# A change to a kernel

A Trainium2 kernel in raw Bass. Each change is traced through the code before it is run; then its result is given, and at the end why.

## The inputs

From the reference program:

~~~python
D_MODEL = 1024
BATCH = 1
SEQ = 512
DEPTH = 2
CTX_LEN = 256
GRID_W = 64
HEAD_DIM = 64
N_HEADS_A = 8
N_KV_A = 2
N_HEADS_B = 8
N_KV_B = 2
WINDOW = 128
BLOCK = 128
D_FF = -(-8 * D_MODEL // (3 * 256)) * 256
ROPE_THETA = 10000.0
NORM_EPS = 1e-6
NEG_INF = -1e30
Q_A = N_HEADS_A * HEAD_DIM
KV_A = N_KV_A * HEAD_DIM
Q_B = N_HEADS_B * HEAD_DIM
KV_B = N_KV_B * HEAD_DIM
IN_SIZES = (Q_A, KV_A, KV_A, Q_B, KV_B, KV_B, D_MODEL, D_MODEL)
IN_COLS = Q_A + 2 * KV_A + Q_B + 2 * KV_B + 2 * D_MODEL
ROPE_BASE = 10000.0
RW_HEADS = 4
RW_HEAD_DIM = 64
RW_DIM = RW_HEADS * RW_HEAD_DIM
RW_DECAY_RANK = 32
RW_A_RANK = 32
RW_V_RANK = 32
RW_GATE_RANK = 64
RW_GN_EPS = 64e-5
RW_IN = 3 * RW_DIM + RW_DECAY_RANK + RW_A_RANK + RW_GATE_RANK
RET_HEADS = 4
RET_HEAD_DIM = 64
RET_DIM = RET_HEADS * RET_HEAD_DIM
RET_CHUNK = 128
RET_IN = 4 * RET_DIM
MLA_HEADS = 8
MLA_NOPE = 64
MLA_ROPE = 32
MLA_V = 64
MLA_Q_RANK = 384
MLA_KV_RANK = 256
MLA_DIM = MLA_HEADS * MLA_V
ATTN_BLOCK = 128
def setup_inputs(seed=0):
    out = dict(first_inputs(seed))
    for name, value in second_inputs(seed + 1).items():
        if name != "x":
            out[name + "_2"] = value
    return out
def setup_inputs(seed=0):
    import zlib
    import numpy as np
    out = dict(_drawn_inputs(seed))
    spreads = {}
    factors = {'b_ada': 2.802,
     'norm1_g': 8.0,
     'norm2_g': 4.044,
     'q_norm_g': 8.0,
     'k_norm_g': 8.0,
     'sink_a': 8.0,
     'rw_w2_2': 3.706,
     'rw_a0_2': 3.879,
     'rw_k_k_2': 3.875,
     'rw_gn_w_2': 2.873,
     'rw_gn_b_2': 8.0,
     'rw_v0_2': 200.0,
     'mla_q_norm_2': 7.486,
     'mla_kv_norm_2': 4.463,
     'rw_v1_2': 8.0,
     'rw_v2_2': 8.0}
    for name, (base, spread) in spreads.items():
        noise = np.random.default_rng([zlib.crc32(name.encode()), seed]).standard_normal(out[name].shape)
        drawn = base * np.exp(spread * noise) if base else spread * noise
        out[name] = jnp.asarray(drawn.astype(out[name].dtype))
    for name, factor in factors.items():
        out[name] = (out[name] * factor).astype(out[name].dtype)
    return out
~~~

## The kernel

This version passes the check below. Parts that the changes do not touch are left out, as marked.

~~~python
from contextlib import ExitStack
import numpy as np
import concourse.bass as bass
from concourse import mybir
F32 = mybir.dt.float32
F32R = mybir.dt.float32r
I32 = mybir.dt.int32
ALU = mybir.AluOpType
ACT = mybir.ActivationFunctionType
AX_X = mybir.AxisListType.X
P = 128
D = 1024
KD = D // P
S = 512
C = 256
T = S + C
DEPTH = 2
HD = 64
HEADS = 8
# ... lines 20 to 22 left out
KF = DFF // P
EPS = 1e-6
NEG = -1e30
BANK = 512
# ... lines 27 to 29 left out
Z_KA, Z_VA, Z_KB, Z_VB, Z_QA, Z_QB, Z_GA, Z_GB = 0, 1, 2, 3, 4, 8, 12, 20
# ... lines 31 to 36 left out
Q_RANK, KV_RANK, NOPE, ROPE = 384, 256, 64, 32
# ... lines 38 to 53 left out
    at = 0
    for row, m in parts:
# ... lines 56 to 60 left out
def weight_stream(a):
# ... lines 62 to 70 left out
        out.append(np.stack([gate, up], axis=1).reshape(-1, P, UNIT))
        out.append(col_units(a["w_ffn_down"][l]))
    for l in range(DEPTH):
# ... lines 74 to 85 left out
        kv = a["mla_w_kv_up_2"][l].reshape(KV_RANK, HEADS, 2, HD)
        for part in range(2):
# ... lines 88 to 91 left out
        out.append(np.stack([gate, up], axis=1).reshape(-1, P, UNIT))
# ... lines 93 to 123 left out
def constants():
    i = np.arange(P)
    same = (i[:, None] // HD) == (i[None, :] // HD)
    before = i[:, None] < i[None, :]
    upto = i[:, None] <= i[None, :]
    c = {"ident": np.eye(P), "mean_all": np.full((P, P), 1.0 / D), "mean_head": same / HD, "sum_head": same * 1.0}
    c["rot1"] = rotation([(64 * h + 32 * x + f, 64 * h + 32 * x + 16 + f)
                          for h in range(2) for x in range(2) for f in range(16)])
    inv = (THETA ** (-np.arange(0, 32, 2, dtype=np.float32) / 32)).astype(np.float32)
    tok = np.arange(S)
    pos = np.stack([tok // GRID_W, tok % GRID_W]).astype(np.float32)
# ... lines 135 to 142 stand in the diff
    same = (i[:, None] // CHUNK) == (i[None, :] // CHUNK)
    before = i[:, None] < i[None, :]
    c = {}
# ... lines 146 to 150 left out
    c["inv_mla"] = np.where((i >= NOPE) & (i < NOPE + ROPE), mla[i % 16], 0.0)[:, None]
# ... lines 152 to 165 left out
def pack(parts):
    at, where, rows = 0, {}, []
    for name, m in parts.items():
        where[name] = (at, m.shape[1])
        at += m.shape[1]
        rows.append(np.asarray(m, np.float32))
    return np.ascontiguousarray(np.concatenate(rows, axis=1)), where
class Count:
    def __init__(self, sem):
        self.sem, self.base = sem, 0
    def at(self, n):
        return self.base + n
class Chain:
    def __init__(self, sem):
        self.sem, self.base, self.step, self.loop = sem, 0, 0, None
    def link(self, engine, ins):
        self.step += 1
        ins.then_inc(self.sem, 1)
        value = self.base + self.step
        engine.wait_ge(self.sem, value if self.loop is None else self.loop + value)
    def enter(self, i, per):
        self.base, self.step = self.base + self.step, 0
# ... lines 188 to 190 left out
        self.base, self.step, self.loop = self.base + times * self.per, 0, None
class Gemm:
    def __init__(self, tiles, body, units, parts, segs):
        self.tiles, self.body, self.units, self.parts, self.segs = tiles, body, units, parts, segs
        self.turns = (tiles - 2) // body if (tiles - 2) // body >= 2 else 0
def for_tiles(engine, g, emit, chain=None, links=0):
# ... lines 197 to 206 left out
def build(nc, dram, where, where1, where2, n_units):
    with ExitStack() as ctx:
# ... lines 209 to 213 left out
        def at(name, shape, offset=None, dt=F32):
            if offset is None:
                offset = place["end"]
                place["end"] += -(-4 * int(np.prod(shape[1:])) // 32) * 32
            return nc.alloc_sbuf_tensor_at(name, shape, dt, offset=offset, align_bytes=32), offset
        ring, _ = at("ring", [P, RING, UNIT])
        xL, _ = at("xL", [P, KD, S])
        xC, _ = at("xC", [P, KD, C])
        hL, h_at = at("hL", [P, KD, S])
        hC, _ = at("hC", [P, KD, C])
        low, _ = at("low", [P, KD * T], h_at, F32R)
        high, high_at = at("high", [P, KD * T], None, F32R)
        arena, arena_at = at("arena", [P, Z_TILES * T])
        arena_r, _ = at("arena_r", [P, Z_TILES * T], arena_at, F32R)
        small, _ = at("small", [P, sum(n for _, n in where.values())])
        const, _ = at("const", [P, sum(n for _, n in where1.values())])
        mod, _ = at("mod", [P, 48, 2])
        gain, _ = at("gain", [P, 2, KD, 2])
# ... lines 232 to 238 stand in the diff
        rstd, _ = at("rstd", [P, 2, T])
        vtok, _ = at("vtok", [P, T // P, 2 * P])
        w_high, _ = at("w_high", [P, SPLIT, UNIT], work_at, F32R)
# ... lines 242 to 244 left out
        ada_high, _ = at("ada_high", [P, ADA_SPLIT, UNIT], h_at, F32R)
        ada_low, _ = at("ada_low", [P, ADA_SPLIT, UNIT], high_at, F32R)
        state, _ = at("state", [P, 2, P], high_at)
        inverses, _ = at("inverses", [P, 2, 2, 2, 2, P], high_at + 4 * 2 * P)
        ps = ctx.enter_context(nc.psum_tensor("ps", [P, 8 * BANK], F32))
# ... lines 250 to 269 left out
        chain_v, chain_s, chain_g = chain("chain_v"), chain("chain_s"), chain("chain_g")
# ... lines 271 to 273 left out
        def col(name, n=0, w=1):
            at, _ = where[name]
            return small[:, at + n:at + n + w]
        def con(name):
            at, n = where1[name]
            return const[:, at:at + n]
        def bank(n, w=BANK):
            return ps[:, n * BANK:n * BANK + w]
        stream = {"used": 0, "sent": 0, "split": 0}
        def load_units(sync, upto):
            first, upto = stream["sent"], min(upto, n_units)
# ... lines 285 to 300 left out
        def wait_unit(pe, u, turns=0, i=None):
            value = 16 * (u // RING + 1)
            pe.wait_ge(landed[u % RING].sem, value if i is None else i * (16 * turns) + value)
        def split_unit(act, dve, v, c, i, turns, w_high=w_high, w_low=w_low, SPLIT=SPLIT):
            slot, place = (stream["split"] + c) % SPLIT, (stream["used"] + c) % RING
            if act:
# ... lines 307 to 309 left out
                act.activation(w_high[:, slot, :], ring[:, place, :], ACT.Copy).then_inc(unit_high.sem, 1)
# ... lines 311 to 314 left out
        def split_first(act, dve, gemms):
            tiles = gemms[0].split
# ... lines 317 to 334 left out
        def gemm_tensor(pe, g):
            assert not g.turns or (g.body * g.units) % RING == 0
            def emit(t, c, i):
# ... lines 338 to 342 left out
                for p, part in enumerate(g.parts):
                    for n, (unit, kt, k) in enumerate(part):
                        v = g.first + c * g.units + unit
                        if v not in seen:
                            seen.add(v)
                            pe.wait_ge(unit_free.sem, t * g.units + (stream["used"] + g.first + unit + 1))
# ... lines 349 to 362 left out
        def wait_tile(engine, g, t):
            engine.wait_ge(split_used.sem, t * g.units + (stream["split"] + g.first + g.units))
# ... lines 365 to 374 left out
        def sum_squares(pool, total):
            for t in range(1, KD):
# ... lines 377 to 379 left out
                pool.tensor_tensor(tmp[:, 1, 0:total], tmp[:, 1, 0:total], tmp[:, 0, 0:total],
                                   ALU.add).then_inc(squares_sum.sem, 1)
# ... lines 382 to 395 left out
        def split_hidden(both):
            spans = [arena_r[:, n:n + S] for n in range(KF * T if both else KF * S, (Z_TILES * T if both else CONST2) - S + 1, S)]
            spans += [high[:, n:n + S] for n in range(0, KD * T, S)]
            after = max(0, KF - len(spans))
# ... lines 400 to 409 left out
        with nc.Block() as block:
            @block.sync
            def _(sync):
                sync.dma_start(small[:, :], dram["small"]).then_inc(params_in.sem, 16)
                sync.dma_start(const[:, :], dram["const1"]).then_inc(params_in.sem, 16)
                sync.dma_start(csil[:, :, :], dram["cond"]).then_inc(params_in.sem, 16)
                load_units(sync, RING)
                sync.dma_start(xL[:, :, :], dram["x"]).then_inc(tokens_in.sem, 16)
                sync.dma_start(xC[:, :, :], dram["ctx"]).then_inc(tokens_in.sem, 16)
                sync.wait_ge(params_in.sem, 48)
            @block.vector
            def _(dve):
                dve.memset(eps[:, 0:1], EPS).then_inc(left_v.sem, 1)
                dve.memset(eps[:, 1:2], 64e-5).then_inc(left_v.sem, 1)
                dve.wait_ge(high_ready.sem, 1)
                dve.tensor_tensor(cond[:, :, 2:4], csil[:, :, :], cond[:, :, 0:2].bitcast(F32), ALU.subtract)
            @block.scalar
            def _(act):
                act.wait_ge(params_in.sem, 48)
                act.activation(csil[:, :, :], csil[:, :, :], ACT.Silu).then_inc(left_s.sem, 1)
                act.wait_ge(left_s.sem, 1)
                act.activation(cond[:, :, 0:2], csil[:, :, :], ACT.Copy).then_inc(high_ready.sem, 1)
        left_v.base, left_s.base, high_ready.base, params_in.base = 2, 1, 1, 48
# ... lines 433 to 464 left out
                def _(sync):
                    load_units(sync, stream["used"] + total + RING)
# ... lines 467 to 487 left out
                def _(act):
                    splits(act, None)
                if l == 0:
                    @block.gpsimd
                    def _(pool):
                        sum_squares(pool, T)
# ... lines 494 to 523 left out
                def _(pe):
                    pe.matmul(bank(0), con("mean_all"), tmp[:, 1, 0:S], start=True, stop=True).then_inc(pe_ready.sem, 1)
                @block.scalar
                def _(act):
                    act.wait_ge(pe_ready.sem, pe_ready.at(1))
                    act.activation(rstd[:, 0, 0:S], bank(0), ACT.Abs_reciprocal_sqrt, bias=eps[:, 0:1]).then_inc(act_ready.sem, 1)
                    for t in range(KD if again else 0):
                        act.wait_ge(vec_ready.sem, vec_ready.at(t + 1))
                        squares(act, t, stream_segs(False))
                @block.vector
                def _(dve):
                    dve.wait_ge(act_ready.sem, act_ready.at(1))
                    inverse_root(dve, rstd[:, 0, 0:S], bank(0), EPS, rstd[:, 1, 0:S])
                    for k in range(KD):
                        dve.scalar_tensor_tensor(xL[:, k, :], xL[:, k, :], gain_of(k), rstd[:, 0, 0:S],
                                                 ALU.mult, ALU.mult).then_inc(vec_ready.sem, 1)
                if again:
                    @block.gpsimd
                    def _(pool):
                        sum_squares(pool, S)
# ... lines 544 to 548 left out
        class Norm:
# ... lines 550 to 558 left out
            def scalar(self, act, gemms):
                act.wait_ge(pe_ready.sem, pe_ready.at(1))
                act.activation(tmp[:, 0, 0:self.total], self.mean, ACT.Abs_reciprocal_sqrt,
                               bias=eps[:, 0:1]).then_inc(act_ready.sem, 1)
# ... lines 563 to 574 left out
            def maker(self, k):
                before = sum(p <= k for p in self.pools)
# ... lines 577 to 615 left out
        def project(gemms, evict, normed=None, beside=None):
            total = sum(g.tiles * g.units for g in gemms)
            first = 0
# ... lines 619 to 623 left out
                def _(sync):
                    if beside:
                        beside.sync(sync)
                    load_units(sync, stream["used"] + total + RING)
                saved = left_v.base, left_s.base
                @block.tensor
                def _(pe):
                    if normed:
                        normed.tensor(pe)
                    for g in gemms:
                        gemm_tensor(pe, g)
                        finish_gemm(g)
                left_v.base, left_s.base = saved
                @block.vector
                def _(dve):
                    if normed:
                        normed.vector(dve, gemms)
                    else:
                        split_first(None, dve, gemms)
                    for g in gemms:
                        def emit(t, c, i):
                            split_ahead(None, dve, g, t, c, i)
                            evict.vector(dve, g, t, c)
                        for_tiles(dve, g, emit, chain_v, evict.links)
                        finish_gemm(g)
# ... lines 649 to 667 left out
                    def _(pool):
                        if normed:
                            normed.gpsimd(pool)
                        if beside:
                            beside.gpsimd(pool)
                if evict.sums:
                    @block.gpsimd
                    def _(pool):
                        sum_squares(pool, T if len(gemms[0].segs) == 2 else S)
# ... lines 677 to 684 left out
        class ToZ:
# ... lines 686 to 690 left out
            def scalar(self, act, g, t, c):
                if g.on_scalar:
                    wait_tile(act, g, t)
                    act.activation(z[:, bass.ds(t + g.z0, 1), S:T].rearrange("p a t -> p (a t)"),
                                   bank(4 * (c % 2) + 1, C), ACT.Copy).then_inc(left_s.sem, 1)
# ... lines 696 to 703 left out
        def heads_norm_rope(l):
# ... lines 705 to 707 left out
            turned = [Z_KA] + [Z_QA + j for j in range(4)] + [Z_KB] + [Z_QB + j for j in range(4)]
            per = 3
            with nc.Block() as block:
                @block.tensor
                def _(pe):
# ... lines 713 to 719 left out
                    for m, (tile, g, a, b) in enumerate(normed):
# ... lines 721 to 728 left out
                        for c in range(per * m, min(per * m + per, len(copies))):
# ... lines 730 to 732 left out
                            pe.transpose(bank(6 + c % 2, P), z[:, (Z_VA, Z_VB)[v], n * P:n * P + P],
                                         con("ident")).then_inc(values_in.sem, 1)
# ... lines 735 to 738 left out
                def _(act):
                    def square(m):
# ... lines 741 to 743 left out
                        act.activation(work[:, m % 2, a:b], z[:, tile, a:b], ACT.Square).then_inc(act_ready.sem, 1)
                    square(0)
                    square(1)
                    for m, (tile, g, a, b) in enumerate(normed):
# ... lines 748 to 751 left out
                        act.activation(rstd[:, m % 2, a:b], ps[:, at:at + b - a], ACT.Abs_reciprocal_sqrt,
                                       bias=eps[:, 0:1]).then_inc(act_second.sem, 1)
                        if m + 2 < len(normed):
                            square(m + 2)
                        for c in range(per * m, min(per * m + per, len(copies))):
                            v, n = copies[c]
                            act.wait_ge(values_in.sem, values_in.at(c + 1))
                            act.activation(vtok[:, n, v * P:v * P + P], bank(6 + c % 2, P), ACT.Copy).then_inc(left_s.sem, 1)
# ... lines 760 to 765 stand in the diff
                            dve.wait_ge(act_second.sem, act_second.at(m + 1))
                            at = 2 * (m % 2) * BANK
                            inverse_root(dve, rstd[:, m % 2, a:b], ps[:, at:at + b - a], EPS, newton[:, a:b])
                            dve.scalar_tensor_tensor(z[:, tile, a:b], z[:, tile, a:b], col(f"{g}{l}"), rstd[:, m % 2, a:b],
# ... lines 770 to 773 left out
                        dve.tensor_tensor(tmp[:, m % 2, 0:S], bank(4 + m % 2), con("sin1"), ALU.mult).then_inc(left_v.sem, 1)
                @block.gpsimd
                def _(pool):
                    for m, tile in enumerate(turned):
                        pool.wait_ge(pe_second.sem, pe_second.at(m + 1))
                        chain_g.link(pool, pool.tensor_tensor(z[:, tile, 0:S], z[:, tile, 0:S], con("cos1"), ALU.mult))
                        pool.wait_ge(left_v.sem, left_v.at(m + 1))
                        pool.tensor_tensor(z[:, tile, 0:S], z[:, tile, 0:S], tmp[:, m % 2, 0:S],
                                           ALU.add).then_inc(pool_ready.sem, 1)
# ... lines 783 to 787 left out
            vec_ready.base += len(normed)
            pe_second.base += len(turned)
            left_v.base += len(turned)
# ... lines 791 to 918 stand in the diff
                width = S + C * (len(g.segs) - 1)
                for z0 in (Z_GA, Z_GB):
                    gate = z[:, bass.ds(t + z0, 1), 0:width].rearrange("p a t -> p (a t)")
                    ins = act.activation(gate, gate, ACT.Sigmoid)
                ins.then_inc(act_ready.sem, 1)
            def vector(self, dve, g, t, c):
# ... lines 925 to 935 left out
                dve.tensor_tensor(gate, gate, tmp[:, 0, 0:width], ALU.add).then_inc(left_v.sem, 1)
# ... lines 937 to 964 left out
        def gemm(tiles, body, units, parts, segs, split, on_scalar=False):
# ... lines 966 to 968 left out
        def mlp(both, gate, normed, beside=None):
# ... lines 970 to 977 left out
        class Trig:
# ... lines 979 to 985 left out
            def gpsimd(self, pool):
# ... lines 987 to 996 left out
                for inv in ("inv_ret", "inv_mla"):
                    link(pool.tensor_scalar(self.ang, self.pos_f, con2(inv), None, ALU.mult))
                    for shift in (0.0, np.pi / 2):
# ... lines 1000 to 1006 left out
                        link(pool.tensor_scalar(red, red, shift, 3.1415925, ALU.add, ALU.min))
                        pool.tensor_scalar(red, red, -3.1415925, None, ALU.max).then_inc(trig_in.sem, 1)
                        m += 1
            def scalar(self, act):
                for m, table in enumerate((sin_ret, cos_ret, sin_mla, cos_mla)):
                    act.wait_ge(trig_in.sem, trig_in.at(m + 1))
                    act.activation(table, self.red[m], ACT.Sin)
        for l in range(DEPTH):
            both = l == 0
# ... lines 1016 to 1022 stand in the diff
            project([gemm(KD, 4, 1, K8, segments(both), split_h(both, z[:, Z_GA:Z_GB, 0:S], z[:, Z_GA:Z_GB, S:T]))], Residual(16))
            mlp(both, 40, Norm(both, lambda k, s: gain[:, 1, k, s:s + 1], lambda k, s: mod[:, 24 + k, s:s + 1]),
                Trig() if l == DEPTH - 1 else None)
        norm(lambda k: col("final1", k), True)
# ... lines 1027 to 1029 left out
        v_first = hC[:, 0:4, :].rearrange("p (a b) t -> p a (b t)", a=2)
# ... lines 1031 to 1040 left out
        def rwkv_prepare(l):
# ... lines 1042 to 1048 left out
            with nc.Block() as block:
                @block.sync
                def _(sync):
                    load_units(sync, u0 + n_units_here + RING)
# ... lines 1053 to 1082 left out
                def _(act):
# ... lines 1084 to 1091 left out
                    if l > 0:
                        act.activation(rstd[0:RW_V, 0, 0:S], ps[0:RW_V, 6 * BANK:7 * BANK], ACT.Copy).then_inc(v_in.sem, 1)
# ... lines 1094 to 1109 left out
                    for n, (dst, scale) in enumerate(((t0, 1.0), (t1, 1.0), (t0, -1.0), (t1, 1.0))):
                        act.wait_ge(expo_in.sem, expo_in.at(n + 1))
                        act.activation(dst, dst if n in (0, 3) else W_L, ACT.Exp, scale=scale).then_inc(expo_out.sem, 1)
                @block.vector
                def _(dve):
                    link = lambda ins: chain_v.link(dve, ins)
                    for m, tile in enumerate(order):
# ... lines 1117 to 1119 left out
                        dve.scalar_tensor_tensor(x, d, col(f"mu{l}", tile), x, ALU.mult,
                                                 ALU.add).then_inc(shifted.sem, 1)
# ... lines 1122 to 1180 left out
        def rwkv_scan(l):
            tiles = S // P
            heads = [(m, 2 * (m % 2) + m // 2) for m in range(4)]
# ... lines 1184 to 1192 left out
            part = square(tmp[:, 0, 0:512])
# ... lines 1194 to 1201 left out
            def wide(name):
# ... lines 1203 to 1208 left out
            with nc.Block() as block:
                @block.tensor
                def _(pe):
                    def products(n, a, half, left, right):
                        for m, h in heads:
                            row = slice(HD * (h % 2), HD * (h % 2) + HD)
# ... lines 1215 to 1320 left out
                def _(pool):
                    for n in range(tiles):
                        pool.wait_ge(prod_out.sem, prod_out.at(3 * n + 1))
                        for step in range(1, 6):
                            done = 5 * n + step
                            last = 5 * n if step < 3 else done - 2
                            if last:
                                pool.wait_ge(part_in.sem, part_in.at(2 * last))
                            pool.tensor_tensor(off[step % 2], A_T, wide(f"merge{step}"), ALU.mult).then_inc(mask_out.sem, 1)
# ... lines 1330 to 1367 left out
                def _(dve):
# ... lines 1369 to 1386 left out
                            dve.tensor_tensor(every, every, con("ident").unsqueeze(1).to_broadcast([P, 8, P]),
                                              ALU.add).then_inc(prod_out.sem, 1)
# ... lines 1389 to 1408 left out
                    def chunk(n, step):
# ... lines 1410 to 1415 left out
                        for j in range(2):
                            for e in range(2):
                                rows, cols = slice(HD * e, HD * e + HD), slice(HD * e, HD * e + HD)
                                st = state[rows, j, cols]
# ... lines 1420 to 1463 left out
        def rwkv_finish(l):
# ... lines 1465 to 1467 left out
            with nc.Block() as block:
                @block.tensor
                def _(pe):
                    for n in range(2):
                        mm = pe.matmul(bank(n), con("mean_head"), y[:, n, :], start=True, stop=True)
                    mm.then_inc(fin_p.sem, 1)
                    rotation.tensor(pe, 0)
                    rotation.tensor(pe, 1)
                    pe.wait_ge(fin_s.sem, fin_s.at(1))
                    for n in range(2):
                        mm = pe.matmul(bank(2 + n), con("mean_head"), squares[:, n, :], start=True, stop=True)
                    mm.then_inc(fin_p.sem, 1)
                    rotation.tensor(pe, 2)
                    rotation.tensor(pe, 3)
                @block.gpsimd
                def _(pool):
                    for m in range(4):
                        rotation.gpsimd(pool, m)
                @block.scalar
                def _(act):
                    act.wait_ge(fin_v.sem, fin_v.at(1))
                    act.activation(squares, centred, ACT.Square).then_inc(fin_s.sem, 1)
                    act.wait_ge(fin_p.sem, fin_p.at(2))
                    act.activation(root, two(2), ACT.Abs_reciprocal_sqrt, bias=eps[:, 1:2]).then_inc(fin_s.sem, 1)
# ... lines 1492 to 1521 left out
        class Latents:
# ... lines 1523 to 1533 left out
            def scalar_roots(self, act, first):
                for m, tile, rank, g in lat_groups:
                    act.wait_ge(lat_sum.sem, lat_sum.at(m + 1))
                    act.activation(lat_inverse[:, m, :], bank(first + m), ACT.Abs_reciprocal_sqrt, bias=eps[:, 0:1],
                                   scale=D / rank).then_inc(lat_root.sem, 1)
# ... lines 1539 to 1552 left out
        def retention(l):
# ... lines 1554 to 1559 left out
            with nc.Block() as block:
# ... lines 1561 to 1564 left out
                def _(pe):
# ... lines 1566 to 1573 left out
                    for i in range(len(steps) + 1):
                        if i == 6:
                            latents.tensor(pe, 6)
                        if i < len(steps):
# ... lines 1578 to 1580 left out
                            row = slice(HD * (h % 2), HD * (h % 2) + HD)
                            pe.matmul(bank(score_bank(i), S - n * P), z2[row, Z2_RK + h // 2, n * P:n * P + P],
                                      z2[row, Z2_RQ + h // 2, n * P:S], start=True, stop=True).then_inc(ret_s.sem, 1)
                        if i >= 1:
                            n, h = steps[i - 1]
                            pe.wait_ge(ret_p.sem, ret_p.at(i))
                            row = slice(HD * (h % 2), HD * (h % 2) + HD)
# ... lines 1588 to 1595 left out
                def _(act):
                    for m in range(S // P):
                        act.wait_ge(ret_v.sem, ret_v.at(m + 1))
                        act.activation(v_t[:, m, :], bank(6 + m % 2, 2 * P), ACT.Copy).then_inc(ret_vout.sem, 1)
# ... lines 1600 to 1606 left out
                    act.activation(root, ps[:, 0:2 * BANK].rearrange("p (a t) -> p a t", a=2), ACT.Abs_reciprocal_sqrt,
                                   bias=eps[:, 0:1]).then_inc(ret_end.sem, 1)
# ... lines 1609 to 1626 left out
        q_m = arena[:, 0:HEADS * S].rearrange("p (h t) -> p h t", t=S)
        k_m = arena[:, Z2:Z2 + HEADS * S].rearrange("p (h t) -> p h t", t=S)
        v_m = arena[:, Z2 + HEADS * S:Z2 + HEADS * S + (S // P) * HEADS * HD].rearrange("p (m c) -> p m c", m=S // P)
        up_in = count("up_in")
        up_out_v, up_out_s = count("up_out_v"), count("up_out_s")
        def up_projections(l):
            u0 = stream["used"]
            QK = NOPE + ROPE
# ... lines 1635 to 1653 left out
            with nc.Block() as block:
                @block.sync
                def _(sync):
                    load_units(sync, u0 + 5 + RING)
# ... lines 1658 to 1694 left out
                def _(pool):
                    for m in range(HEADS + 1):
                        rotation.gpsimd(pool, m)
                @block.vector
                def _(dve):
                    for n in range(n_tiles):
                        if n % 2 == 0:
                            wait_up(dve, n)
                            take(n, dve.tensor_copy).then_inc(up_out_v.sem, 1)
                        if n in jobs:
                            rotation.vector(dve, jobs[n])
                    dve.wait_ge(rot_out.sem, rot_out.at(1))
                    dve.tensor_copy(k_m[NOPE:QK, 0:HEADS // 2, :], shared)
                @block.scalar
                def _(act):
                    for n in range(1, n_tiles, 2):
                        wait_up(act, n)
                        take(n, lambda out, src: act.activation(out, src, ACT.Copy)).then_inc(up_out_s.sem, 1)
                    act.wait_ge(rot_out.sem, rot_out.at(1))
                    act.activation(k_m[NOPE:QK, HEADS // 2:HEADS, :], shared, ACT.Copy)
            rotation.finish()
            stream["used"] += 5
            up_in.base += n_tiles - len(last)
            up_out_v.base += n_tiles // 2
            up_out_s.base += n_tiles // 2
# ... lines 1720 to 1735 stand in the diff
            project([g], ToZ(), Norm(False, lambda k, s: col(f"attn{l}", k)))
            rwkv_prepare(l)
            rwkv_scan(l)
# ... lines 1739 to 1741 left out
            project([gemm(KD, 4, 1, K8, segments(False), split_h(False, hL, hC))], Residual(None))
            mlp(False, None, Norm(False, lambda k, s: col(f"ffn{l}", k)))
        norm(lambda k: col("final2", k), False)
        with nc.Block() as block:
            @block.sync
            def _(sync):
                sync.dma_start(dram["out"], xL[:, :, :]).then_inc(out_sent.sem, 16)
                sync.wait_ge(out_sent.sem, 16)
# ... lines 1750 to 1767 left out
def kernel(**inputs):
    import concourse.bacc as bacc
    from concourse.bass_utils import run_bass_kernel_spmd
    arrays, where, where1, where2 = laid_out(inputs)
# ... lines 1772 to 1775 left out
~~~

## The check

Each version is built for the chip and then run in the instruction-level simulator with its race detector on. The run must end, and the outputs must be finite and agree with the reference within bounds. A version can fail by a data race, a semaphore race, a deadlock, NaN or inf, wrong values, a read of memory that it has not written, or a refusal by the build. The simulator fills memory that was never written with NaN and refuses most reads of bytes that still belong to an earlier tile. The race detector takes semaphore waits and drains, with what follows from them, as order. Queue order serves between TensorE's matmuls and transposes, except in the row-tile case below; on another engine it does not order a compute instruction's write after an earlier compute instruction's read, whatever the distance. It also counts as data races, when nothing orders them, two engines on one PSUM bank and 32-partition quadrant, reads included; two matmuls from different row tiles of one tiling mode into one bank and quadrant; and two Pool instructions in which different Q7 cores both read or both write the same 16 partitions, the cores being counted from each operand's start partition. A wait on an engine's compute instruction covers its earlier compute instructions. Most reads of SBUF or PSUM bytes last written under another tensor's name are refused, padding included.

## Change 1, to the kernel above

~~~diff
--- before.py
+++ after.py
@@ -135,8 +135,8 @@
     f = i % HD
     ang = (pos[f // 32] * inv[f % 16][:, None]).astype(np.float32).astype(np.float64)
     c["cos1"], c["sin1"] = np.cos(ang), np.sin(ang)
-    c["mask_prev"] = np.where(i[None, :] >= i[:, None], 0.0, NEG)
-    c["mask_next"] = np.where(i[None, :] <= i[:, None], 0.0, NEG)
+    before, after = np.where(i[None, :] >= i[:, None], 0.0, NEG), np.where(i[None, :] <= i[:, None], 0.0, NEG)
+    c["mask_band"] = np.concatenate([before, np.zeros((P, 3 * P)), after], axis=1)
     return c
 def constants2():
     i = np.arange(P)
@@ -232,7 +232,8 @@
         csil, _ = at("csil", [P, KD, 2])
         cond, _ = at("cond", [P, KD, 4], None, F32R)
         eps, _ = at("eps", [P, 2])
-        stat, _ = at("stat", [P, 4, 8])
+        stat, _ = at("stat", [P, 32])
+        neg_sink, _ = at("neg_sink", [P, 8])
         decay_end, _ = at("decay_end", [P, 2, S // CHUNK])
         tmp, _ = at("tmp", [P, 2, T])
         work, work_at = at("work", [P, 2, T])
@@ -760,6 +761,7 @@
                 @block.vector
                 def _(dve):
                     newton = hL[:, 0:3, :].rearrange("p a t -> p (a t)")
+                    dve.tensor_scalar(neg_sink[:, :], col(f"sink{l}", 0, 8), -1.0, None, ALU.mult)
                     for m in range(len(turned)):
                         if m < len(normed):
                             tile, g, a, b = normed[m]
@@ -791,128 +793,167 @@
             pool_ready.base += len(turned)
         scores_in, max_out, exp_out, probs_out = (count(n) for n in ("scores_in", "max_out", "exp_out", "probs_out"))
         turned_in, turned_out, heads_in, heads_out = (count(n) for n in ("turned_in", "turned_out", "heads_in", "heads_out"))
-        def attention(tasks, scale):
-            n = len(tasks)
-            T_AT, O_AT = 2048, 2048 + 896
+        probs = at("probs", [P, 2, 2, T], high_at)[0]
+        turned = at("turned", [P, 2, 2, T], high_at + 4 * 4 * T)[0]
+        def attention(pairs, scale):
+            n = len(pairs)
+            T_AT, O_AT = 2048, 3584
+            def scores_at(i, e):
+                return e * 1024 + (i % 2 * BANK if pairs[i]["keys"] <= BANK else 0)
+            def clear_of(i):
+                if i and (pairs[i]["keys"] > BANK or pairs[i - 1]["keys"] > BANK):
+                    return i
+                return max(0, i - 1)
+            def turned_at(i, e):
+                return T_AT + e * pairs[i]["keys"]
             with nc.Block() as block:
                 @block.tensor
                 def _(pe):
+                    def scores(i):
+                        pair = pairs[i]
+                        for e in range(2):
+                            if clear_of(i):
+                                pe.wait_ge(exp_out.sem, exp_out.at(2 * (clear_of(i) - 1) + e + 1))
+                            if pair["wide"] or e:
+                                for c in range(len(pair["scores"][0])):
+                                    for f in ((e,) if pair["wide"] else (0, 1)):
+                                        q, k, at, w = pair["scores"][f][c]
+                                        to = scores_at(i, f) + at
+                                        mm = pe.matmul(ps[:, to:to + w], q, k, start=True, stop=True)
+                                if pair["wide"]:
+                                    mm.then_inc(scores_in.sem, 1)
+                        if not pair["wide"]:
+                            mm.then_inc(scores_in.sem, 2)
+                    def turn(j):
+                        pair = pairs[j]
+                        tiles = pair["keys"] // P
+                        for e in range(2):
+                            pe.wait_ge(probs_out.sem, probs_out.at(2 * j + e + 1))
+                            if j:
+                                pe.wait_ge(turned_out.sem, turned_out.at(2 * j))
+                            for m in range(tiles):
+                                to = turned_at(j, e) + m * P
+                                mm = pe.transpose(ps[:, to:to + P], probs[:, j % 2, e, m * P:m * P + P], con("ident"))
+                            mm.then_inc(turned_in.sem, 1)
+                    def values(j):
+                        pair = pairs[j]
+                        pe.wait_ge(turned_out.sem, turned_out.at(2 * j + 2))
+                        if j:
+                            pe.wait_ge(heads_out.sem, heads_out.at(j))
+                        tiles = pair["keys"] // P
+                        for m in range(tiles):
+                            for e in range(2):
+                                mm = pe.matmul(ps[e * HD:e * HD + HD, O_AT:O_AT + P], pair["values"][e][m],
+                                               turned[:, j % 2, e, m * P:m * P + P], start=(m == 0), stop=(m == tiles - 1))
+                        mm.then_inc(heads_in.sem, 1)
+                    for i in range(n + 2):
+                        if i < n:
+                            scores(i)
+                        if 0 <= i - 1 < n:
+                            turn(i - 1)
+                        if 0 <= i - 2 < n:
+                            values(i - 2)
+                @block.vector
+                def _(dve):
+                    def maxima(i):
+                        pair = pairs[i]
+                        st, keys = stat[:, 8 * (i % 4):8 * (i % 4) + 8], pair["keys"]
+                        for e in range(2):
+                            dve.wait_ge(scores_in.sem, scores_in.at(2 * i + e + 1))
+                            part = ps[:, scores_at(i, e):scores_at(i, e) + keys]
+                            if pair["mask"] is not None:
+                                chain_v.link(dve, dve.tensor_tensor_reduce(
+                                    part, part, pair["mask"], 1.0, -3e38, ALU.add, ALU.max, st[:, e:e + 1]))
+                            else:
+                                chain_v.link(dve, dve.tensor_reduce(st[:, e:e + 1], part, AX_X, ALU.max))
+                            if pair["sink"] is not None:
+                                dve.tensor_scalar(st[:, 2 + e:3 + e], st[:, e:e + 1], -scale, pair["sink"][e][1],
+                                                  ALU.mult, ALU.min).then_inc(max_out.sem, 1)
+                            else:
+                                dve.tensor_scalar(st[:, 2 + e:3 + e], st[:, e:e + 1], -scale, None,
+                                                  ALU.mult).then_inc(max_out.sem, 1)
+                    def normalize(j):
+                        pair, st = pairs[j], stat[:, 8 * (j % 4):8 * (j % 4) + 8]
+                        dve.wait_ge(exp_out.sem, exp_out.at(2 * j + 2))
+                        if pair["sink"] is not None:
+                            chain_v.link(dve, dve.tensor_tensor(st[:, 4:6], st[:, 4:6], st[:, 6:8], ALU.add))
+                        chain_v.link(dve, dve.reciprocal(st[:, 4:6], st[:, 4:6]))
+                        for e in range(2):
+                            p = probs[:, j % 2, e, 0:pair["keys"]]
+                            dve.tensor_scalar(p, p, st[:, 4 + e:5 + e], None, ALU.mult).then_inc(probs_out.sem, 1)
+                    def heads(j):
+                        dve.wait_ge(heads_in.sem, heads_in.at(j + 1))
+                        dve.tensor_copy(pairs[j]["y"], ps[:, O_AT:O_AT + P]).then_inc(heads_out.sem, 1)
                     for i in range(n + 3):
                         if i < n:
-                            t, b = tasks[i], (i % 2) * 1024
-                            if i >= 2:
-                                pe.wait_ge(exp_out.sem, exp_out.at(i - 1))
-                            for q, k, at, w in t["scores"]:
-                                pe_part = ps[:, b + at:b + at + w]
-                                mm = pe.matmul(pe_part, q, k, start=True, stop=True)
-                            mm.then_inc(scores_in.sem, 1)
-                        if 0 <= i - 2 < n:
-                            j = i - 2
-                            t, b = tasks[j], T_AT + (j % 2) * 1024
-                            pe.wait_ge(probs_out.sem, probs_out.at(j + 1))
-                            if j >= 2:
-                                pe.wait_ge(turned_out.sem, turned_out.at(j - 1))
-                                pe.wait_ge(heads_out.sem, heads_out.at(j - 1))
-                            for m in range(t["keys"] // P):
-                                mm = pe.transpose(ps[:, b + m * P:b + m * P + P], work[:, j % 2, m * P:m * P + P],
-                                                  con("ident"))
-                            mm.then_inc(turned_in.sem, 1)
+                            maxima(i)
                         if 0 <= i - 3 < n:
-                            j = i - 3
-                            t, b = tasks[j], (j % 2) * 1024
-                            pe.wait_ge(turned_out.sem, turned_out.at(j + 1))
-                            for m, v in enumerate(t["values"]):
-                                mm = pe.matmul(ps[t["base"]:t["base"] + HD, b + O_AT:b + O_AT + P], v,
-                                               tmp[:, j % 2, m * P:m * P + P], start=(m == 0), stop=(m == len(t["values"]) - 1))
-                            mm.then_inc(heads_in.sem, 1)
-                @block.vector
-                def _(dve):
-                    for i in range(n + 4):
-                        if 0 <= i - 4 < n:
-                            j = i - 4
-                            t, b = tasks[j], (j % 2) * 1024
-                            dve.wait_ge(heads_in.sem, heads_in.at(j + 1))
-                            dve.tensor_copy(t["y"], ps[t["base"]:t["base"] + HD, b + O_AT:b + O_AT + P]).then_inc(heads_out.sem, 1)
-                        if i < n:
-                            t, b, st = tasks[i], (i % 2) * 1024, stat[:, i % 4, :]
-                            dve.wait_ge(scores_in.sem, scores_in.at(i + 1))
-                            for at, mask in t["masks"]:
-                                part = ps[:, b + at:b + at + P]
-                                ins = dve.tensor_tensor(part, part, mask, ALU.add)
-                            if t["masks"]:
-                                chain_v.link(dve, ins)
-                            chain_v.link(dve, dve.tensor_reduce(st[:, 0:1], ps[:, b:b + t["keys"]], AX_X, ALU.max))
-                            if t["sink"] is not None:
-                                chain_v.link(dve, dve.tensor_scalar(st[:, 1:2], st[:, 0:1], scale, t["sink"], ALU.mult, ALU.max))
-                                dve.tensor_scalar(st[:, 2:3], st[:, 1:2], -1.0, None, ALU.mult).then_inc(max_out.sem, 1)
-                            else:
-                                dve.tensor_scalar(st[:, 2:3], st[:, 0:1], -scale, None, ALU.mult).then_inc(max_out.sem, 1)
-                        if 0 <= i - 1 < n:
-                            j = i - 1
-                            t, st = tasks[j], stat[:, j % 4, :]
-                            dve.wait_ge(exp_out.sem, exp_out.at(j + 1))
-                            if t["sink"] is not None:
-                                chain_v.link(dve, dve.tensor_tensor(st[:, 3:4], st[:, 3:4], st[:, 4:5], ALU.add))
-                            chain_v.link(dve, dve.reciprocal(st[:, 5:6], st[:, 3:4]))
-                            p = work[:, j % 2, 0:t["keys"]]
-                            dve.tensor_scalar(p, p, st[:, 5:6], None, ALU.mult).then_inc(probs_out.sem, 1)
+                            heads(i - 3)
+                        if 0 <= i < n:
+                            normalize(i)
                 @block.scalar
                 def _(act):
-                    for i in range(n + 2):
-                        if 0 <= i - 2 < n:
-                            j = i - 2
-                            t, b = tasks[j], T_AT + (j % 2) * 1024
-                            act.wait_ge(turned_in.sem, turned_in.at(j + 1))
-                            if j >= 2:
-                                act.wait_ge(heads_in.sem, heads_in.at(j - 1))
-                            act.activation(tmp[:, j % 2, 0:t["keys"]], ps[:, b:b + t["keys"]], ACT.Copy).then_inc(turned_out.sem, 1)
+                    def copy(j, e):
+                        keys = pairs[j]["keys"]
+                        act.wait_ge(turned_in.sem, turned_in.at(2 * j + e + 1))
+                        if j >= 2:
+                            act.wait_ge(heads_in.sem, heads_in.at(j - 1))
+                        act.activation(turned[:, j % 2, e, 0:keys], ps[:, turned_at(j, e):turned_at(j, e) + keys],
+                                       ACT.Copy).then_inc(turned_out.sem, 1)
+                    def exponent(i, e):
+                        pair, st = pairs[i], stat[:, 8 * (i % 4):8 * (i % 4) + 8]
+                        keys = pair["keys"]
+                        act.wait_ge(max_out.sem, max_out.at(2 * i + e + 1))
+                        if i >= 2:
+                            act.wait_ge(turned_in.sem, turned_in.at(2 * (i - 2) + e + 1))
+                        ins = act.activation(probs[:, i % 2, e, 0:keys], ps[:, scores_at(i, e):scores_at(i, e) + keys],
+                                             ACT.Exp, bias=st[:, 2 + e:3 + e], scale=scale, accum_out=st[:, 4 + e:5 + e])
+                        if pair["sink"] is not None:
+                            ins = act.activation(st[:, 6 + e:7 + e], pair["sink"][e][0], ACT.Exp, bias=st[:, 2 + e:3 + e])
+                        ins.then_inc(exp_out.sem, 1)
+                    for i in range(n + 1):
+                        if i >= 1:
+                            copy(i - 1, 0)
                         if i < n:
-                            t, b, st = tasks[i], (i % 2) * 1024, stat[:, i % 4, :]
-                            act.wait_ge(max_out.sem, max_out.at(i + 1))
-                            ins = act.activation(work[:, i % 2, 0:t["keys"]], ps[:, b:b + t["keys"]], ACT.Exp,
-                                                 bias=st[:, 2:3], scale=scale, accum_out=st[:, 3:4])
-                            if t["sink"] is not None:
-                                ins = act.activation(st[:, 4:5], t["sink"], ACT.Exp, bias=st[:, 2:3])
-                            ins.then_inc(exp_out.sem, 1)
-            for c in (scores_in, max_out, exp_out, probs_out, turned_in, turned_out, heads_in, heads_out):
-                c.base += n
-        def tasks1(l):
-            tasks, own = [], []
+                            exponent(i, 0)
+                            exponent(i, 1)
+                        if i >= 1:
+                            copy(i - 1, 1)
+            for c, m in ((scores_in, 2), (max_out, 2), (exp_out, 2), (probs_out, 2), (turned_in, 2), (turned_out, 2),
+                         (heads_in, 1), (heads_out, 1)):
+                c.base += m * n
+        def pairs1(l):
+            pairs, own = [], []
+            halves = (slice(0, HD), slice(HD, 2 * HD))
+            ctx_tiles = [S // P, S // P + 1]
+            def v_of(branch, e, tiles):
+                return [vtok[:, m, branch * P + e * HD:branch * P + e * HD + HD] for m in tiles]
             for pair in range(4):
-                for kv in range(2):
-                    base, head = kv * HD, pair + 4 * kv
-                    row = slice(base, base + HD)
-                    sink = col(f"sink{l}", head)
-                    def v_of(branch, n):
-                        return vtok[:, n, branch * P + base:branch * P + base + HD]
-                    ctx_tiles = [S // P, S // P + 1]
-                    for n in range(S // P):
-                        q = z[row, Z_QA + pair, n * P:n * P + P]
-                        near = [m for m in (n - 1, n, n + 1) if 0 <= m < S // P]
-                        scores = [(q, z[row, Z_KA, S:T], 0, C),
-                                  (q, z[row, Z_KA, near[0] * P:near[0] * P + 2 * P], C, 2 * P)]
-                        if len(near) == 3:
-                            scores.append((q, z[row, Z_KA, near[2] * P:near[2] * P + P], 2 * C, P))
-                        masks = []
-                        if n > 0:
-                            masks.append((C, con("mask_prev")))
-                        if n + 1 < S // P:
-                            masks.append((C + (len(near) - 1) * P, con("mask_next")))
-                        tasks.append({"scores": scores, "masks": masks, "keys": C + len(near) * P, "sink": sink,
-                                      "values": [v_of(0, m) for m in ctx_tiles + near], "base": base,
-                                      "y": hL[row, pair, n * P:n * P + P]})
-                        q = z[row, Z_QB + pair, n * P:n * P + P]
-                        tasks.append({"scores": [(q, z[row, Z_KB, 0:S], 0, S), (q, z[row, Z_KB, S:T], S, C)],
-                                      "masks": [], "keys": T, "sink": None, "base": base,
-                                      "values": [v_of(1, m) for m in range(T // P)],
-                                      "y": hL[row, 4 + pair, n * P:n * P + P]})
-                    for n in range(C // P if l == 0 else 0):
-                        for branch, (zq, zk) in enumerate(((Z_QA, Z_KA), (Z_QB, Z_KB))):
-                            own.append({"scores": [(z[row, zq + pair, S + n * P:S + n * P + P], z[row, zk, S:T], 0, C)],
-                                          "masks": [], "keys": C, "sink": sink if branch == 0 else None, "base": base,
-                                          "values": [v_of(branch, m) for m in ctx_tiles],
-                                          "y": hC[row, 4 * branch + pair, n * P:n * P + P]})
-            return tasks + own
+                sink = [(col(f"sink{l}", pair + 4 * e), neg_sink[:, pair + 4 * e:pair + 4 * e + 1]) for e in range(2)]
+                for n in range(S // P):
+                    near = [m for m in (n - 1, n) if m >= 0]
+                    after = [n + 1] if n + 1 < S // P else []
+                    w = len(near) * P
+                    scores = [[(z[r, Z_QA + pair, n * P:n * P + P], z[r, Z_KA, near[0] * P:near[0] * P + w], 0, w),
+                               (z[r, Z_QA + pair, n * P:n * P + P], z[r, Z_KA, S:T], w, C)] +
+                              [(z[r, Z_QA + pair, n * P:n * P + P], z[r, Z_KA, m * P:m * P + P], w + C, P) for m in after]
+                              for r in halves]
+                    keys = w + C + len(after) * P
+                    first = 0 if n else P
+                    pairs.append({"scores": scores, "mask": con("mask_band")[:, first:first + keys], "keys": keys,
+                                  "wide": False, "sink": sink, "y": hL[:, pair, n * P:n * P + P],
+                                  "values": [v_of(0, e, near + ctx_tiles + after) for e in range(2)]})
+                    pairs.append({"scores": [[(z[r, Z_QB + pair, n * P:n * P + P], z[r, Z_KB, 0:S], 0, S),
+                                              (z[r, Z_QB + pair, n * P:n * P + P], z[r, Z_KB, S:T], S, C)] for r in halves],
+                                  "mask": None, "keys": T, "wide": False, "sink": None, "y": hL[:, 4 + pair, n * P:n * P + P],
+                                  "values": [v_of(1, e, range(T // P)) for e in range(2)]})
+                for n in range(C // P if l == 0 else 0):
+                    for branch, (zq, zk) in enumerate(((Z_QA, Z_KA), (Z_QB, Z_KB))):
+                        own.append({"scores": [[(z[r, zq + pair, S + n * P:S + n * P + P], z[r, zk, S:T], 0, C)] for r in halves],
+                                    "mask": None, "keys": C, "wide": False, "sink": sink if branch == 0 else None,
+                                    "y": hC[:, 4 * branch + pair, n * P:n * P + P],
+                                    "values": [v_of(branch, e, ctx_tiles) for e in range(2)]})
+            return pairs + own
         class Merge:
             links, sums = 1, False
             def scalar(self, act, g, t, c):
@@ -1016,7 +1057,7 @@
             adaln(l)
             input_projection(l, Norm(True, lambda k, s: gain[:, 0, k, s:s + 1], lambda k, s: mod[:, k, s:s + 1]))
             heads_norm_rope(l)
-            attention(tasks1(l), HD ** -0.5)
+            attention(pairs1(l), HD ** -0.5)
             project([gemm(KD, 4, 1, [[(0, k, k) for k in range(4)], [(0, 4 + k, 4 + k) for k in range(4)]],
                           segments(both), split_h(both, hL, hC))], Merge())
             act_ready.base += KD
@@ -1720,16 +1761,16 @@
         def mla(l):
             up_projections(l)
             QK = NOPE + ROPE
-            tasks = []
-            for h in range(HEADS):
-                base = HD * (h % 2)
+            pairs = []
+            for h in range(0, HEADS, 2):
                 for n in (0, 3, 1, 2):
                     keys = (n + 1) * P
-                    tasks.append({"scores": [(q_m[0:QK, h, n * P:n * P + P], k_m[0:QK, h, 0:keys], 0, keys)],
-                                  "masks": [(n * P, con("mask_next"))], "keys": keys, "sink": None, "base": base,
-                                  "values": [v_m[:, m, h * HD:h * HD + HD] for m in range(n + 1)],
-                                  "y": hL[base:base + HD, 4 + h // 2, n * P:n * P + P]})
-            attention(tasks, QK ** -0.5)
+                    pairs.append({"scores": [[(q_m[0:QK, h + e, n * P:n * P + P], k_m[0:QK, h + e, 0:keys], 0, keys)]
+                                             for e in range(2)],
+                                  "mask": con("mask_band")[:, 5 * P - keys:5 * P], "keys": keys, "wide": True, "sink": None,
+                                  "values": [[v_m[:, m, (h + e) * HD:(h + e) * HD + HD] for m in range(n + 1)] for e in range(2)],
+                                  "y": hL[:, 4 + h // 2, n * P:n * P + P]})
+            attention(pairs, QK ** -0.5)
         for l in range(DEPTH):
             g = gemm(Z2_TILES, 4, 1, K8, segments(False), split_h(False, hL, hC))
             g.z0, g.zL = 0, z2
~~~

### Trace

1. The diff in order.
 - constants: `mask_prev` and `mask_next` become one `mask_band` of 5 × 128 columns.
 - Buffers: `stat` is [P, 32], `neg_sink` [P, 8] is new.
 - heads_norm_rope: one DVE write of `neg_sink`.
 - attention: tasks become pairs of heads (e = 0, 1). `probs` and `turned` are new names over `high`. Scores sit at PSUM columns 0..2047, turned tiles at 2048 + e·keys, outputs at 3584. The PE, DVE and ACT programs and the bases of all eight semaphores are rewritten.
 - pairs1 and mla: task lists become pair lists, the key order of the windowed branch is previous, own, context, next, and MLA is marked `wide`.

2. Space. `probs` takes 2·2·768·4 = 12288 bytes per partition from `high_at`. `turned` begins at `high_at + 4 * 4 * T` = +12288 and takes another 12288. `high` is KD·T·4 = 24576 bytes, so both fit exactly. `neg_sink` adds 32 bytes. ACT writes `probs` by Exp before DVE or PE reads it, and ACT writes `turned` before the value matmuls read it. Both reads are under the writing name. No fault.

3. Mask band. For n = 0: near = [0], w = 128, after = [1], keys = 128 + 256 + 128 = 512, first = 128. The band slice is columns 128..639: zeros for 384, then `after`. For n = 1: near = [0, 1], w = 256, keys 640, slice 0..639: `before` on tile 0, zeros on own and context, `after` on tile 2. For n = 3: keys 512, slice 0..511, no next mask. Values follow `near + ctx_tiles + after`, the same order. For MLA, `[:, 5 * P - keys:5 * P]` puts `after` on the last 128 keys, the causal diagonal. Values agree.

4. Softmax shift. `tensor_scalar(..., -scale, sink[1], mult, min)` gives min(-scale·max, -sink) = -max(scale·max, sink). The sink exponent adds that bias to the sink. `accum_out` goes to column 4 + e and the sink to 6 + e, and DVE adds 4:6 and 6:8. The read of `st[:, e:e+1]` is linked behind the reduction. This closes.

5. Score banks. Does a score write meet a reader? With keys 512, pair 0 uses 0 and 1024 (banks 0, 2). Pair 1 has keys 768: columns 0..767 and 1024..1791 (banks 0, 1 and 2, 3). `clear_of(1)` = 1, so the PE waits `exp_out.at(1)` and at(2), the exponents of pair 0. Pair 2 has 640 keys and waits for pair 1. For two small pairs, `clear_of(i)` = i-1 covers pair i-2, which had the same bank. Exp follows `max_out`, which follows the DVE use. In `pairs1` half 0 uses rows 0-63 and banks 0/1, half 1 uses rows 64-127 and banks 2/3, so its row tiles do not share a bank. Chunks at 0, 256, 512 or 0, 128, 384 cross no bank.

6. Can the programs deadlock? PE trip i: scores(i), turn(i-1), values(i-2). ACT trip i: copy(i-1, 0), exponent(i, 0), exponent(i, 1), copy(i-1, 1). At i = 1, scores(1) needs exp_out 2, given at ACT trip 0. turn(0) needs probs_out 1 and 2, given by DVE trip 0 after exp_out 2. copy(0, 0) needs turned_in 1. exponent(1, 0) needs max_out 3, from DVE trip 1 after scores_in 3. At i = 3, values(1) waits heads_out 1, from `heads(0)` in DVE trip 3 after maxima(3), whose scores(3) the PE issued before values(1). The final trips only drain. The counts 2n and n match the bases. No cycle.

7. `probs` and `turned` reuse. exponent(i, e) waits `turned_in.at(2 * (i - 2) + e + 1)`, so the transposes of that half are complete. copy(j, e) waits `heads_in.at(j - 1)` = values(j-2) done. Both close.

8. Turned banks: do the two halves share a bank while different engines hold them? `turned_at(j, e)` = 2048 + e·keys.
 - keys 512: half 0 is 2048..2559 (bank 4), half 1 is 2560..3071 (bank 5). Separate.
 - keys 768: half 0 is 2048..2815 (banks 4, 5), half 1 is 2816..3583 (banks 5, 6). Bank 5 is shared.
 - keys 640: half 0 is 2048..2687, half 1 begins at 2688, also in bank 5.
 - keys 256: both in bank 4.

9. The waits between them, at pair 1 (j = 1, keys 768). PE, e = 0: waits probs_out 3 and turned_out 2, transposes six tiles, and the last raises turned_in to 3. PE, e = 1: `pe.wait_ge(probs_out.sem, probs_out.at(2 * j + e + 1))` = 4, then `turned_out.at(2 * j)` = 2 again, then six transposes from column 2816, in bank 5. ACT copy(1, 0) waits `turned_in.at(2 * j + e + 1)` = 3 and reads columns 2048..2815, bank 5 included. Its other wait, on heads_in, needs j ≥ 2.

10. Does anything indirect order them? The PE's half 1 would need turned_out 3 from copy(1, 0), but waits only for 2. probs_out 4 comes from DVE normalize(1), which waits exp_out 4, raised by exponent(1, 1), which ACT issues in trip 1, before copy(1, 0) in trip 2. The other way, copy(1, 0) would need turned_in 4 but waits for 3. Its preceding ACT work is pair 1's exponents and copy(0, 1), none dependent on those transposes. The accesses are unordered both ways. All 128 partitions are involved on both sides, so every quadrant is shared. The Trainium skill's PSUM page says a TensorE write and a ScalarE access to one bank × quadrant collide even at disjoint columns, and that the guard must be by bank × quadrant, not by address.

11. Other places: the output bank 7 starts at 3584, where half 1 ends, so it is separate. values(j) waits for heads_out j before writing bank 7 again. The two value matmuls use partitions 0-63 and 64-127 with the full K = 128, so they are column tiles of the same row span. `y` copies keep 128 partitions on both sides. No further fault.

12. Forecast: the first fault is the shared bank 5 at the first 768-key pair, pair 1 of layer 0. It needs no particular timing for a detector based on waits, and it repeats for 640 and 256 keys. Nothing earlier gives a deadlock, a wrong value or an unwritten read. The run should be stopped by a PSUM bank race between the half-1 transposes and the half-0 copy.

Verdict before the run: it fails with a data race (chance of passing: 4 in 100).

### Result

The version failed with a data race.

~~~text
PsumBankConflict: PSUM bank conflict (core 0): Activation READ(ps) and the earlier PE WRITE(ps) both use PSUM bank 5, partitions 0-31, and nothing orders them: the earlier instruction is PE instruction #1650 and engine Activation is only synchronized with PE instructions through #1648.
Prior Instruction I-1858 :  PE Matmult out=[dt.float32@ps_set+2944:[[4096, 128], [1, 128]]] in=[dt.float32@const_59_set:[[2304, 128], [1, 128]], dt.float32@probs_117_set+2432:[[3072, 128], [1, 128]]] start_tensor_calc=True stop_tensor_calc=True is_transpose=True tile_size=(128, 128) tile_position=(0, 0) 
Current Instruction I-3967 : ACT Activation wait:S[turned_in]>=3 out=[dt.float32@turned_118_set+1536:[[3072, 128], [1, 768]]] in=[dt.float32@ps_set+2048:[[4096, 128], [1, 768]], 0, 1, 0] func=ActivationFunctionType.Copy  update:S[turned_out]++1
~~~

## Trying a fix

Steps 8 to 10 found it. PE #1650 writes ps+2944 from probs+2432: pair 1, half 1, tile 1. The Activation reads ps+2048, 768 columns, after turned_in 3, which reaches only PE #1648. Both touch bank 5. The half-0 copy must wait for both halves' transposes.

~~~diff
--- before.py
+++ after.py
@@ -896,5 +896,5 @@
                     def copy(j, e):
                         keys = pairs[j]["keys"]
-                        act.wait_ge(turned_in.sem, turned_in.at(2 * j + e + 1))
+                        act.wait_ge(turned_in.sem, turned_in.at(2 * j + 2))
                         if j >= 2:
                             act.wait_ge(heads_in.sem, heads_in.at(j - 1))
~~~

Both copies now follow all transposes of their pair, and the next pair's transposes already wait for both copies, so banks 4 to 6 change hands in order. The half-1 transposes need only this pair's exponents, which the Activation issues one trip before the copy, so no cycle arises. No count or buffer changes. Score banks, output bank 7 and stat reuse trace clean; what remains is a fault in left-out users of high or in the new reduction's values. Chance of passing: 88 in 100.

The patched version passed the check.

The pass confirms that this bank race is gone and that the added wait closes no cycle; the patched version was not run on a chip. The patch cures the fault. It gives up copying half 0 during half 1's transposes, also at 512 keys, where the banks differ. "must wait" is too strong: half 1 could wait for half 0's copy. "need only this pair's exponents" is false: half 1 also waits for `probs_out` and `turned_out.at(2 * j)`.

## Why change 1 failed

The deciding rule is one engine per PSUM bank and 32-partition quadrant unless ordered. The check applies it, and the Trainium skill's PSUM page states it even for disjoint columns. Before the change, `T_AT + (j % 2) * 1024` gave neighbouring tasks separate banks, and each copy waited for all transposes of its task. On a chip, overlapping accesses would do harm: that page measures `PSUM_COLLISION` and wrong read data.

The trace in hindsight. Steps 8 to 10 decided it and hold: step 8 found the shared bank, step 9 the copy's short wait, and step 10 ruled out an indirect order in both directions. The patched version leaves the packing as it is and changes only the wait, so the missing order was the fault. Its pass also supports the closures of steps 2 to 7 and 11 under this check.

To carry over. When a rewrite packs two separately signalled tiles at a stride that need not be a multiple of a PSUM bank, list the banks of each tile for every size used. Where they share one in a common 32-partition quadrant and different engines write and read them, check that the reader of the first is ordered after the writer of the second, or that writer after that reader, by a direct wait or through other waits.
